# A change to a kernel

A Trainium2 kernel in raw Bass. Each change is traced through the code before it is run; then its result is given, and at the end why.

## The inputs

From the reference program:

~~~python
D_MODEL = 2048
BATCH = 1
SEQ = 256
DEPTH = 2
N_A = DEPTH // 2
N_B = DEPTH - N_A
SSM_WIDTH = D_MODEL
SSM_GROUP = 16
SSM_GROUPS = SSM_WIDTH // SSM_GROUP
SSM_STATE = 64
N_HEADS = 16
N_KV = 4
HPG = N_HEADS // N_KV
HEAD_DIM = D_MODEL // N_HEADS
ATT_WIDTH = N_HEADS * HEAD_DIM
N_BRANCH = 3
CMP_LEN = 32
CMP_STRIDE = 16
SEL_LEN = 64
SEL_TOPK = 16
WINDOW = 512
WIN_QBLOCK = 128
SEL_QCHUNK = 32
SEL_BONUS = 1e3
NEG = -1e30
EPS = 1e-6
DEPTH_2 = 1
GDN_HEADS = 8
GDN_HEAD_DIM = 128
GDN_WIDTH = GDN_HEADS * GDN_HEAD_DIM
GDN_CONV = 4
GDN_CHUNK = 64
MOBA_HEADS = 8
MOBA_HEAD_DIM = 128
MOBA_WIDTH = MOBA_HEADS * MOBA_HEAD_DIM
MOBA_BLOCK = 256
MOBA_TOPK = 3
MOBA_Q_CHUNK = 16
REL_BUCKETS = 32
REL_MAX_DIST = 2048
D_FF = ((8 * D_MODEL // 3 + 255) // 256) * 256
PROJ_SPLITS = (GDN_WIDTH,) * 4 + (GDN_HEADS,) * 2 + (MOBA_WIDTH,) * 3 + (D_MODEL,) * 2
D_PROJ = sum(PROJ_SPLITS)
RMS_EPS = 1e-6
NEG_INF = -1e30
_drawn_inputs = setup_inputs
def setup_inputs(seed=0):
    out = dict(first_inputs(seed))
    for name, value in second_inputs(seed + 1).items():
        if name != "x":
            out[name + "_2"] = value
    return out
def setup_inputs(seed=0):
    import zlib
    import numpy as np
    out = dict(_drawn_inputs(seed))
    spreads = {}
    factors = {'norm_g': 8.0,
     'mod_b': 8.0,
     'ssm_lam_re': 8.0,
     'ssm_b_glu': 8.0,
     'kv_norm_g': 8.0,
     'kv_mod_b': 8.0,
     'cmp_pe': 8.0,
     'cmp_b1': 8.0,
     'cmp_b2': 26.499,
     'q_norm_w_2': 6.084,
     'k_norm_w_2': 5.703}
    for name, (base, spread) in spreads.items():
        noise = np.random.default_rng([zlib.crc32(name.encode()), seed]).standard_normal(out[name].shape)
        drawn = base * np.exp(spread * noise) if base else spread * noise
        out[name] = __import__('jax').numpy.asarray(drawn.astype(out[name].dtype))
    for name, factor in factors.items():
        out[name] = (out[name] * factor).astype(out[name].dtype)
    return out
~~~

## The kernel

This version passes the check below. Parts that the changes do not touch are left out, as marked.

~~~python
import math
from contextlib import ExitStack
import numpy as np
import concourse.bass as bass
import concourse.mybir as mybir
F32 = mybir.dt.float32
ALU = mybir.AluOpType
ACT = mybir.ActivationFunctionType
AX_X = mybir.AxisListType.X
ds = bass.ds
P = 128
T = 256
TT = T // P
D = 2048
KD = D // P
QUARTER = KD // 4
RING = 4
SLOT_COLS = 256
SLOT = KD * SLOT_COLS
# ... lines 20 to 24 left out
GH, CH = 8, 64
# ... lines 26 to 41 left out
for _name, _n in COLS:
    COL[_name] = (sum(n for _, n in COLS[:len(COL)]), _n)
NCOLS = sum(n for _, n in COLS)
CONSTS = [("ident", 128), ("causal", 256), ("cum", 128), ("same", 128), ("decay_neg", 128),
          ("strict", 64), ("cmp_neg", 30), ("cmp_one", 30), ("iota", 256)]
CON = {}
# ... lines 48 to 64 stand in the diff
LBASE = {n: sum(c for _, c in LATE[:k]) for k, (n, _) in enumerate(LATE)}
LCOUNT = dict(LATE)
LSLOTS = sum(c for _, c in LATE)
EARLY = sum(n for _, n in ORDER)
# ... lines 69 to 71 left out
SPLIT_INDEX = {x: m for m, x in enumerate(SPLITS)}
# ... lines 73 to 75 left out
def build(nc, t):
    ctx = ExitStack()
    with ctx:
        def sb(name, shape):
            return ctx.enter_context(nc.sbuf_tensor(name, shape, F32))
        def sem(name):
            return ctx.enter_context(nc.semaphore(name))
        ring = sb("ring", [P, RING, SLOT])
        xT = sb("xT", [P, KD, T])
        hT = sb("hT", [P, KD, T])
        arena = sb("arena", [P, 6 * 4096])
        E = sb("E", [P, 2048])
        W = sb("W", [P, 2048])
# ... lines 89 to 93 left out
        w_gate = sb("w_gate", [P, KD, 48])
        w_beta = sb("w_beta", [P, KD, 16])
# ... lines 96 to 100 left out
        mod = sb("mod", [P, 128])
        gain = sb("gain", [P, KD])
        rstd = sb("rstd", [P, T])
        small = sb("small", [P, 328])
        bank = [ctx.enter_context(nc.psum_tensor(f"bank{k}", [P, 512], F32)) for k in range(RING)]
        aux = ctx.enter_context(nc.psum_tensor("aux", [P, 2048], F32))
        def B(k, lo=0, n=4096):
            return arena[:, 4096 * k + lo:4096 * k + lo + n]
        def tiles(ap):
            return ap.rearrange("p (j n) -> p j n", n=T)
        def col(name, lo=0, n=None):
            o, m = COL[name]
            return cols[:, o + lo:o + lo + (m - lo if n is None else n)]
# ... lines 114 to 116 left out
        ident = cst("ident")
        def A(k, lo=0, n=512):
            return aux[:, 512 * k + lo:512 * k + lo + n]
# ... lines 120 to 123 left out
        SH0, SC0, GT0, KSH, KSC, SH1, SC1, GT1 = (mod[:, 16 * k:16 * k + 16] for k in range(8))
        cols_in = sem("cols_in")
        x_in = sem("x_in")
        x_again = sem("x_again")
        params_in = sem("params_in")
        weights_in = [sem(f"weights_in{k}") for k in range(RING)]
        products = sem("products")
        slot_free = [sem(f"slot_free{k}") for k in range(RING)]
        acc_ready = sem("acc_ready")
        acc_used = sem("acc_used")
        c_ready = sem("c_ready")
# ... lines 135 to 141 stand in the diff
        h_ready = sem("h_ready")
        x_ready = sem("x_ready")
        stored = sem("stored")
        def wait_free(eng, n, r):
            eng.wait_ge(slot_free[n % RING], r + n // RING + 1)
        def wait_landed(eng, n, r):
            eng.wait_ge(weights_in[n % RING], 16 * r + 16 * (n // RING + 1))
        def load(sp, n, r, src):
            dst, from_ = src
            wait_free(sp, n, r)
# ... lines 152 to 159 stand in the diff
                    for x, (n, r) in enumerate(mod_slots(name, i, p)):
                        load(sp, n, r, mod_src(i, 2 * PAIRS[name] + 2 * p + x))
# ... lines 162 to 167 left out
        def tiles_of(name, count=SLOT):
            view = t["t_" + name]
            def src(i, k):
                from_ = view[k:k + 1] if isinstance(i, int) and i == 0 else view[ds(4 * i + k, 1)]
                return (lambda slot: slot[:, 0:count]), from_.rearrange("o p n -> (o p) n")
            return src
        def steps(eng, name, body, count=None):
            count = DENSE[name] if count is None else count
            if count // 4 > 1:
                with eng.Fori(0, count // 4) as i:
                    for k in range(4):
                        body(i, k)
            else:
                for k in range(count - count % 4):
                    body(0, k)
            for k in range(count - count % 4, count):
                body(0, k)
# ... lines 185 to 190 stand in the diff
            wait_landed(pe, n, r)
            wait_free(pe, n, r)
            return n % RING
        def dense(pe, name, act, kd=KD, ready=None):
            def body(i, k):
                s = slot_ready(pe, name, i, k)
                w = ring[:, s, :].rearrange("p (j n) -> p j n", n=SLOT_COLS)
                for f in range(2):
                    for j in range(kd):
                        if ready and k == 0 and f == 0 and j % ready[2] == 0:
                            pe.wait_ge(ready[0], ready[1] + j // ready[2] + 1)
                        last = nc.tensor.matmul(bank[s][:, T * f:T * f + T], w[:, j, P * f:P * f + P], act[:, j, :],
                                                start=j == 0, stop=j == kd - 1)
                last.then_inc(products, 1)
            if name not in TURNS:
                steps(pe, name, body)
                return
            pairs = DENSE[name] // 2
            for m in range(DENSE[name]):
                body(m // 4, m % 4)
# ... lines 211 to 216 stand in the diff
            for f in range(2):
                for j in range(KD):
                    if ready and f == 0 and j % QUARTER == 0:
                        pe.wait_ge(ready[0], ready[1] + j // QUARTER + 1)
                    last = nc.tensor.matmul(bank[s][:, T * f:T * f + T], w[:, j, P * f:P * f + P], act[:, j, :],
                                            start=j == 0, stop=j == KD - 1)
            last.then_inc(products, 1)
        def dense_piece(s, act, first, count):
# ... lines 225 to 229 left out
            if first + count == 2 * KD:
                last.then_inc(products, 1)
        def dense_rows(pe, name, act):
            def body(i, k):
# ... lines 234 to 239 left out
                last.then_inc(products, 1)
# ... lines 241 to 262 left out
        def mod_columns(pe, name, i, k):
            def column(x, f):
                at = 512 * MOD_BANK[name] + 4 * k + 2 * x + f
                return aux[:, slice(8 * i + at, 8 * i + at + 1) if isinstance(i, int) else ds(8 * i + at, 1)]
            pe.wait_ge(acc_ready, 2 * i + TURNS[name] + k + 1)
            for x in range(2):
                for f in range(2):
                    last = nc.tensor.matmul(column(x, f), ACC[name][:, k % 2, x, P * f:P * f + P], ones[:, 0:1],
                                            start=True, stop=True)
            last.then_inc(acc_used, 1)
# ... lines 273 to 280 left out
            nc.vector.tensor_tensor(mod[:, at:at + 16], A(MOD_BANK[name], 0, 16), col("mod_b", at, 16), ALU.add)
            dve.drain()
        def mod_rows(n, out):
            w = ring[:, n % RING, :].rearrange("p (j n) -> p j n", n=SLOT_COLS)
            for a in range(KD // 4):
                for q in range(4):
                    j = 4 * a + q
                    last = nc.tensor.matmul(out[32 * q:32 * q + 32, :], c_act[:, j:j + 1].to_broadcast([P, 32]), w[:, j, :],
                                            start=a == 0, stop=a == KD // 4 - 1)
            last.then_inc(rows_ready_m, 1)
        def mod_row_columns(stage, dst):
            for f in range(2):
                last = nc.tensor.matmul(dst[:, f:f + 1], stage[:, P * f:P * f + P], sel[:], start=True, stop=True)
            last.then_inc(cols_ready, 1)
# ... lines 295 to 302 left out
        def drain_to(act, name, dst, func=ACT.Copy, scale=1.0):
            def body(i, k):
                s = product_ready(act, name, i, k)
                at = slice(2 * k, 2 * k + 2) if isinstance(i, int) else ds(8 * i + 2 * k, 2)
                nc.scalar.activation(dst[:, at, :], bank[s][:].rearrange("p (f n) -> p f n", f=2), func,
                                     scale=scale).then_inc(slot_free[s], 1)
            steps(act, name, body)
        def wait_drained(eng, name):
            n = BASE[name] + COUNT[name] - 1
            eng.wait_ge(slot_free[n % RING], n // RING + 2)
# ... lines 313 to 341 left out
        SUMS = {"out": 1, "o": 2, "out2": 3}
# ... lines 343 to 403 left out
        GAINED = {"o": B(5), "out2": B(3)}
        gained_ready = sem("gained_ready")
        def pe_ahead(pe, name, w, out):
            x, ready = tiles(GAINED[name]), 8 * (SUMS[name] - 2)
# ... lines 408 to 473 left out
        def dve_rstd(dve, k):
            dve.wait_ge(std_ready, k + 1)
            nc.vector.reciprocal(rstd[:], rstd[:])
            dve.drain()
        def dve_modulated(dve, dst, g, scale, shift, r=None, signal=True):
# ... lines 479 to 540 left out
        def late_load(sp, name, k, count=SLOT):
# ... lines 542 to 547 left out
        def late_stream(sp, name, first=0, last=None):
# ... lines 549 to 557 left out
        def late_plain(pe, name, k, act, first=0, count=None, ready=None, rows=False):
# ... lines 559 to 576 left out
        def late_weights(name, k):
            n, half = LBASE[name] + k, late_half(name)
            return late_raw[n % LRING][:, 0:512 * half].rearrange("p (j a f n) -> p a f j n", a=2, f=2, n=P)
        def late_two_sums(name, k):
            m, half = SPLIT_INDEX[name, k], late_half(name)
# ... lines 582 to 592 left out
        def late_split(pe, name, k, x, t_all, halves, first=0, count=None):
            n, m, half = LBASE[name] + k, SPLIT_INDEX[name, k], late_half(name)
            w, (s1, s2) = late_weights(name, k), late_two_sums(name, k)
            t1, t2, t3, t4 = t_all
# ... lines 597 to 658 left out
        def dve_join(dve, name, k, to):
            v, n, m = nc.vector, LBASE[name] + k, SPLIT_INDEX[name, k]
            one, two = late_bank(n)
            dst = to.rearrange("p f n -> p (f n)")
# ... lines 663 to 676 left out
        def dve_half_sums(dve, x, t_all, parts=(0, 1, 2, 3)):
            v = nc.vector
            t1, t2, t3, t4 = t_all
# ... lines 680 to 709 left out
        zc_halves = [B(4, 1024 * q, 1024).rearrange("p (j n) -> p j n", n=P) for q in range(2)] + [h_quarters[0][1], h_halves[1]]
# ... lines 711 to 717 stand in the diff
                             (small[64:128, 0:64], t["log_step"][1:2, :].to_broadcast([64, 64]))):
                sp.dma_start(dst, src).then_inc(cols_in, 16)
            for dst, src in ((con[:, 0:NCON], t["con"]), (xT[:], t["xT"])):
                sp.dma_start(dst, src).then_inc(x_in, 16)
# ... lines 722 to 729 stand in the diff
                sp.dma_start(dst, src).then_inc(params_in, 16)
        def act_start(act):
            for k in range(RING):
                act.nop().then_inc(slot_free[k], 1)
            act.wait_ge(cols_in, 48)
            nc.scalar.activation(c_act[:], col("c"), ACT.Silu).then_inc(c_ready, 1)
        def dve_start(dve):
            nc.vector.memset(ones[:], 1.0)
            nc.vector.memset(eps[:], EPS)
            dve.wait_ge(x_in, 32)
# ... lines 740 to 801 stand in the diff
        dt, mag, turns, c_re, c_im = (small[:, 64 * k:64 * k + 64] for k in range(5))
        mag2 = dt
        t0, t1, t2, t3, t4, t5, t6, t7 = (W[:, 512 + 64 * k:576 + 64 * k] for k in range(8))
# ... lines 805 to 812 left out
        bT_kept = sem("bT_kept")
# ... lines 814 to 824 left out
        k0_ready = sem("k0_ready")
# ... lines 826 to 835 left out
        def dve_ssm_params(dve):
# ... lines 837 to 886 left out
            v.tensor_tensor(t4, t3, c_im, ALU.mult)
            v.tensor_tensor(t5, t2, c_re, ALU.mult)
            dve.drain()
            v.tensor_tensor(t6, t0, t1, ALU.subtract)
            v.tensor_tensor(t7, t4, t5, ALU.add)
# ... lines 892 to 898 stand in the diff
                v.tensor_tensor(g(re), g(x_re), bc(a_re, 2 * CG), ALU.mult)
# ... lines 900 to 905 stand in the diff
                dve.drain()
                v.tensor_tensor(im, im, tmp, ALU.add)
# ... lines 908 to 923 stand in the diff
                    at = slice(32 * (4 * b + k), 32 * (4 * b + k) + 32)
                    last = nc.tensor.matmul(A(2 + m, 32 * b, 32)[32 * k:32 * k + 32, :], BB[2 + m][:, at], c[:, at],
                                            start=True, stop=True)
            if b == SBLOCKS - 1:
# ... lines 928 to 934 stand in the diff
            dve.drain()
# ... lines 936 to 941 left out
        def act_trig(act, b):
# ... lines 943 to 951 left out
            nc.scalar.activation(COS[b % 2], COS[b % 2], ACT.Copy, scale=-2.0, bias=1.0).then_inc(trig_ready, 1)
# ... lines 953 to 960 left out
        def act_ssm(act):
            def finish(b):
                act.wait_ge(ysum_ready, b + 1)
                nc.scalar.activation(u_all[:, b, :], u_all[:, b, :], ACT.Gelu_apprx_tanh).then_inc(y_kept, 1)
            for b in range(SBLOCKS):
# ... lines 966 to 969 left out
                if b % 2:
                    i, k, n, m, row, turn = z_place(b)
# ... lines 972 to 979 stand in the diff
            nc.scalar.activation(B(1), B(1), ACT.Silu).then_inc(z_kept, 1)
        def pe_ssm(pe):
            def inputs(b):
                pe.wait_ge(bu_used, b + 1)
                for r in range(2):
                    for s in range(2):
                        for k in range(4):
                            rows = slice(32 * k, 32 * k + 32)
# ... lines 988 to 991 left out
            def outputs(b):
# ... lines 993 to 998 left out
                for k in range(4):
                    rows = slice(32 * k, 32 * k + 32)
                    nc.tensor.matmul(y[rows, 0:P], K0[rows, 32 * b:32 * b + 32], u_all[rows, b, 0:P], start=True, stop=False)
                for m, (c, z, r) in enumerate(((CA_RE, zc, 0), (CA_RE, zs, 1), (CA_IM, zs, 0), (CA_IM, zc, 1))):
                    for k in range(4):
                        rows, at = slice(32 * k, 32 * k + 32), 32 * (4 * b + k)
                        nc.tensor.matmul(y[rows, 1:P], c[:, at:at + 32], z[:, k, r, 0:P - 1], start=False, stop=m == 3)
                for m, (c, z, r) in enumerate(((C_RE, zc, 0), (C_RE, zs, 1), (C_IM, zs, 0), (C_IM, zc, 1))):
                    for k in range(4):
# ... lines 1008 to 1014 stand in the diff
                    outputs(b - 1)
# ... lines 1016 to 1021 left out
                if b % 2 == 0:
                    if m:
                        old, old_turn = row_place(m - 1)
                        wait_free(pe, old + RING, old_turn)
# ... lines 1026 to 1030 left out
            wait_free(pe, row + RING, turn)
            mod_row_columns(rstd[:], z_rows[:, 256 + 14:256 + 16])
        def dve_turns(dve, b):
            dve.wait_ge(turns_ready, b + 1)
            nc.vector.tensor_scalar(ROUNDED, PH, ROUND, ROUND, ALU.add, ALU.subtract).then_inc(rounded, 1)
        def dve_ssm(dve):
# ... lines 1037 to 1041 left out
            v.nop().then_inc(bu_used, 1)
            dve_turns(dve, 1)
            for b in range(SBLOCKS):
# ... lines 1045 to 1068 left out
                v.tensor_tensor(zc[:, :, 0, :], z[:, :, 0, :], co3, ALU.mult)
                v.scalar_tensor_tensor(zc[:, :, 1, :], z[:, :, 1, :], -1.0, co3, ALU.mult, ALU.mult)
# ... lines 1071 to 1077 stand in the diff
        def pool_ssm(pool):
            g = nc.gpsimd
            def turns_of(b):
# ... lines 1081 to 1087 left out
                g.tensor_tensor(PH, PH, ROUNDED, ALU.subtract).then_inc(frac_ready, 1)
            pool.wait_ge(angle_ready, 1)
            pool.wait_ge(x_in, 32)
            pool.wait_ge(h_ready, 4)
# ... lines 1092 to 1112 left out
            steps(act, "glu", body)
        def dve_glu(dve):
            for s in range(DENSE["glu"]):
# ... lines 1116 to 1121 left out
                dve.wait_ge(slot_free[n % RING], r + n // RING + 2)
# ... lines 1123 to 1139 left out
        vg = W[:, 1024:1536].rearrange("p (b t n) -> p b t n", b=2, t=TT)
        vcg = W[0:NCMP, 1536:1664]
# ... lines 1142 to 1148 stand in the diff
        vc_kept = sem("vc_kept")
        gates_ready = sem("gates_ready")
# ... lines 1151 to 1171 left out
        def act_kv(act):
            drain_to(act, "kv", tiles(B(4)))
            def body(i, k):
                s = product_ready(act, "kvrow", i, k)
                nc.scalar.copy(v_row[:, k // 2, :, SLOT_COLS * (k % 2):SLOT_COLS * (k % 2) + SLOT_COLS],
                               bank[s][:].rearrange("p (t n) -> p t n", t=TT)).then_inc(slot_free[s], 1)
            steps(act, "kvrow", body)
# ... lines 1179 to 1186 left out
        def pe_cmp(pe):
            pe.wait_ge(cmp_ready, 1)
            for k in range(2):
# ... lines 1190 to 1195 left out
                last.then_inc(products, 1)
# ... lines 1197 to 1202 left out
        def act_cmp(act):
            for k in range(2):
                s = product_ready(act, "cmp", 0, k)
                nc.scalar.activation(hid[:, k, :], bank[s][:, 0:60], ACT.Gelu_apprx_tanh,
                                     bias=col("cmp_b1", k, 1)).then_inc(hid_act, 1)
                act.wait_ge(hid_act, k + 1)
                act.nop().then_inc(slot_free[s], 1)
            act.wait_ge(cmp_out, 1)
            nc.scalar.activation(kcT, A(1, 0, 60), ACT.Identity, bias=col("cmp_b2", 0, 1)).then_inc(kc_kept, 1)
        def dve_cmp(dve):
            dve.wait_ge(cmp_out, 1)
            nc.vector.tensor_tensor(vcr.rearrange("p (h d) -> p h d", h=KV),
# ... lines 1215 to 1220 stand in the diff
                    last = nc.tensor.matmul(A(3, T, T)[32 * q:32 * q + 32, :], w_gate[:, k, first:first + 32], hT[:, k, :],
                                            start=j == 0, stop=j == KD // 2 - 1)
# ... lines 1223 to 1231 left out
        def act_gates_raw(act):
            act.wait_ge(gates_summed, 1)
            nc.scalar.copy(gate_rows, A(3, T, T)).then_inc(gates_raw, 1)
# ... lines 1235 to 1245 left out
        def dve_zc(dve):
            nc.vector.tensor_tensor(gate_fold, ident[:, 0:64], ident[:, 64:128], ALU.add).then_inc(folds_ready, 1)
# ... lines 1248 to 1754 left out
        def sp_solve(sp):
# ... lines 1756 to 1762 left out
            src = Ls.rearrange("h c j i -> (h c) (j i)")
            for c in range(4):
                dst = arena[:, 5 * 4096:6 * 4096]
                dst = bass.AP(tensor=dst.tensor, offset=dst[c:c + 1].offset, ap=[[dst.ap[0][0] * 4, 32], [1, 4096]])
# ... lines 1767 to 1882 left out
        def dve_scan(dve):
# ... lines 1884 to 1888 left out
            for h in range(GH):
                dve.wait_ge(h2_staged, h + 1)
                dve.wait_ge(rows_ready, h + 1)
                for f in range(TT):
                    r = slice(P * f, P * f + P)
                    v.tensor_scalar(kbg[:, r], A(0, P * f, P), scal[:, f:f + 1], None, ALU.mult)
                    for c in range(2):
                        half = slice(CH * c, CH * c + CH)
# ... lines 1897 to 1957 left out
        def dve_norms(dve):
# ... lines 1959 to 1967 left out
            for s in range(2):
# ... lines 1969 to 1975 left out
                v.scalar_tensor_tensor(r, r, (q_scaled, col("k_norm"))[s], aux[:], ALU.mult, ALU.mult).then_inc(norm_used, 1)
# ... lines 1977 to 1980 left out
            v.scalar_tensor_tensor(x, x, col("o_norm"), aux[:], ALU.mult, ALU.mult).then_inc(norm_used, 1)
# ... lines 1982 to 1994 left out
        rel_ready = sem("rel_ready")
# ... lines 1996 to 2004 stand in the diff
            sp.wait_ge(head_done, GH + 1)
# ... lines 2006 to 2012 left out
        def sp_bias(sp):
            sp.wait_ge(rel_out, 32)
            sp.wait_ge(norm_sums, 1)
            R = t["scratch_R"]
            sp.dma_start(B(2, 3072, 2 * P), t["flips"]).then_inc(bias_in, 16)
            for f, first, n in ((0, 0, P), (1, P, T)):
                src = bass.AP(tensor=R.tensor, offset=P - P * f, ap=[[1, P], [512, GH], [1, n]])
                sp.dma_start(bias[:, :, first:first + n], src).then_inc(bias_in, 16)
# ... lines 2021 to 2026 left out
        def act_bias(act):
            act.wait_ge(rel_ready, 1)
            nc.scalar.copy(by_dist[0], A(3, 0, T)[0:GH])
            nc.scalar.copy(by_dist[1], A(3, T, T)[0:GH]).then_inc(rel_kept, 1)
# ... lines 2031 to 2158 left out
        HALF = KD // 2
        PAIRED = KF // 2
        CHUNKS = [(0, HALF), (HALF, HALF), (2 * HALF, PAIRED - 2 * HALF)]
# ... lines 2162 to 2187 left out
        def weights(n, half=HALF):
            return ffn_slot[n % FRING][:, 0:4 * half * P].rearrange("p (j a f n) -> p a f j n", a=2, f=2, n=P)
        def sums(n, half=HALF):
            return [x[:, 0:half * P].rearrange("p (j n) -> p j n", n=P) for x in combo[n % 2]]
        def sp_ffn(sp):
            def load(n, from_, half=HALF):
                sp.dma_start(ffn_slot[n % FRING][:, 0:4 * half * P], from_).then_inc(f_in[n % FRING], 16)
# ... lines 2195 to 2205 left out
            with sp.Fori(0, LOOPS_DOWN) as i:
                for r in range(6):
                    first, half = CHUNKS[r % 3]
# ... lines 2209 to 2211 left out
        def pe_products(n, pair, half, x, halves, begins=True, ends=True):
# ... lines 2213 to 2223 left out
        def pe_ffn(pe):
# ... lines 2225 to 2238 left out
            with pe.Fori(0, LOOPS_DOWN) as i:
                for r in range(6):
                    m, c = r // 3, r % 3
                    first, half = CHUNKS[c]
# ... lines 2243 to 2267 left out
        def dve_combos(dve, n, landed, used, half=HALF):
# ... lines 2269 to 2352 left out
        @block.sync
# ... lines 2354 to 2364 stand in the diff
            stream(sp, "kvrow", tiles_of("kvrow"))
            stream(sp, "cmp", tiles_of("cmp"))
            stream_mixed(sp, "q", tiles_of("q"), mod_tiles)
# ... lines 2368 to 2384 left out
            for q in range(4):
                at = slice(QUARTER * q, QUARTER * q + QUARTER)
                sp.wait_ge(x_ready, 1 + 3 * 8 + QUARTER // 2 * (q + 1))
                sp.dma_start(t["out"][:, at, :], xT[:, at, :]).then_inc(stored, 16)
            sp.wait_ge(stored, 16 * 4)
        @block.tensor
# ... lines 2391 to 2397 stand in the diff
            pe_residual(pe, "out", tiles(B(2)), (glu_ready, 0, 2))
            dense(pe, "kv", tiles(B(0)), ready=(h_ready, 4, QUARTER))
            dense_rows(pe, "kvrow", tiles(B(0)))
            pe_cmp(pe)
            dense(pe, "q", hT, ready=(h_ready, 8, QUARTER))
# ... lines 2403 to 2409 left out
            for s in range(LCOUNT["gdn"]):
# ... lines 2411 to 2414 left out
                if s == AHEAD - 1:
                    pe.wait_ge(h_ready, 16)
# ... lines 2417 to 2465 left out
        def _(act):
            act_start(act)
# ... lines 2468 to 2475 stand in the diff
            act_kv(act)
            act_cmp(act)
            drain_to(act, "q", q_all, ACT.Copy, SCALE)
# ... lines 2479 to 2524 left out
        def _(pool):
# ... lines 2526 to 2532 left out
        def _(dve):
            dve_start(dve)
# ... lines 2535 to 2549 stand in the diff
            dve_cmp(dve)
# ... lines 2551 to 2553 left out
            nc.vector.tensor_tensor(gain[:], col("final_g"), col("mix_g"), ALU.mult)
# ... lines 2555 to 2607 left out
def ring_tiles(x, w_qg, w_in, kv):
    def cut(w):
        return w.reshape(-1, P, w.shape[1] // SLOT_COLS, SLOT_COLS).transpose(2, 1, 0, 3).reshape(w.shape[1] // SLOT_COLS, P, -1)
    def part(w, first, name):
        return cut(w[:, first:first + SLOT_COLS * (COUNT | LCOUNT)[name]])
    z_first = D + 48
# ... lines 2614 to 2620 stand in the diff
        "q": cut(w_qg[:, 0:D]), "zc": part(w_qg, z_first, "zc"),
        "zs": zs.reshape(2, 4, 2, P, SLOT).swapaxes(0, 1).reshape(16, P, SLOT),
        "o": cut(x["nsa_w_o"][0]), "gdn": part(w_in, 0, "gdn"), "za": part(w_in, 3072, "za"),
        "qb": part(w_in, 4112, "qb"), "kb": part(w_in, 4112 + D // 2, "kb"), "vb": part(w_in, 6160, "vb"),
# ... lines 2625 to 2629 left out
def lay_out(x):
# ... lines 2631 to 2648 left out
    kv = x["w_kv"].reshape(D, 6, 512)[:, [0, 1, 2, 4, 3, 5]].reshape(D, 3072)
# ... lines 2650 to 2655 left out
    def rows(w):
        return w.reshape(KD, P, -1).swapaxes(0, 1).reshape(P, -1)
# ... lines 2658 to 2668 left out
    out |= {"t_" + n: w for n, w in ring_tiles(x, w_qg, w_in, kv).items()}
# ... lines 2670 to 2685 left out
~~~

## The check

Each version is built for the chip and then run in the instruction-level simulator with its race detector on. The run must end, and the outputs must be finite and agree with the reference within bounds. A version can fail by a data race, a semaphore race, a deadlock, NaN or inf, wrong values, a read of memory that it has not written, or a refusal by the build. The simulator fills memory that was never written with NaN and refuses most reads of bytes that still belong to an earlier tile.

## Change 1, to the kernel above

~~~diff
--- before.py
+++ after.py
@@ -48,17 +48,19 @@
 for _name, _n in CONSTS:
     CON[_name] = (sum(n for _, n in CONSTS[:len(CON)]), _n)
 NCON = sum(n for _, n in CONSTS)
-ORDER = [("mod0", 16), ("u", 16), ("z", 16), ("glu", 16), ("out", 16), ("kv", 16), ("kvrow", 4),
+ORDER = [("mod0", 24), ("u", 8), ("z", 16), ("glu", 16), ("out", 16), ("kv", 16), ("kvrow", 4),
          ("cmp", 2), ("q", 16)]
 BASE = {}
 for _name, _n in ORDER:
     BASE[_name] = sum(n for _, n in ORDER[:len(BASE)])
 COUNT = dict(ORDER)
 MIXED = ("u", "z", "glu", "out", "kv", "q")
-DENSE = {n: 0 if n == "mod0" else c // 2 if n in MIXED else c for n, c in ORDER}
+DENSE = {n: 0 if n == "mod0" else 8 if n == "u" else c // 2 if n in MIXED else c for n, c in ORDER}
 PBASE = {n: sum(DENSE[m] for m, _ in ORDER[:k]) for k, (n, _) in enumerate(ORDER)}
 PAIRS = {"mod0": 0} | {n: 8 + 4 * k for k, n in enumerate(MIXED)}
 ROWS = ("mod0", "z")
+MOD0 = 16
+STEPS = 8
 LATE = [("zc", 8), ("zs", 16), ("o", 8), ("gdn", 12), ("za", 4), ("qb", 4), ("kb", 4), ("vb", 4),
         ("ga", 8), ("gb", 4), ("gb2", 4), ("bra", 8), ("brb", 8), ("out2", 8)]
 LRING = 3
@@ -135,7 +137,6 @@
         sel_ready = sem("sel_ready")
         rows_ready_m = sem("rows_ready_m")
         cols_ready = sem("cols_ready")
-        mod_ready = sem("mod_ready")
         sq_ready = sem("sq_ready")
         ms_ready = sem("ms_ready")
         std_ready = sem("std_ready")
@@ -152,8 +153,40 @@
             sp.dma_start(dst(ring[:, n % RING, :]), from_).then_inc(weights_in[n % RING], 16)
         def stream(sp, name, src):
             steps(sp, name, lambda i, k: load(sp, BASE[name] + k, i, src(i, k)), COUNT[name])
-        def stream_mod0(sp, src):
-            steps(sp, "mod0", lambda i, k: load(sp, BASE["mod0"] + k, i, src(i, k)), COUNT["mod0"])
+        def mod0_slot(m):
+            return 3 * (m // 2) + m % 2, 8 * (m % 2) + m // 2
+        def slice_slot(step):
+            return 3 * step + 2
+        def whole(name, k):
+            return (lambda slot: slot[:, 0:SLOT]), t["t_" + name][k]
+        def stream_mod0(sp):
+            for step in range(STEPS):
+                for m in (2 * step, 2 * step + 1):
+                    n, tile = mod0_slot(m)
+                    load(sp, n, 0, whole("mod", tile))
+                load(sp, slice_slot(step), 0, ((lambda slot: slot[:, 0:SLOT // 2]), t["t_uk"][step]))
+        U_ROOMS = [arena[:, 4096:8192], xT[:].rearrange("p j n -> p (j n)")]
+        u_in = [sem(f"u_in{q}") for q in range(2)]
+        u_drained = sem("u_drained")
+        def sp_u_rest(sp):
+            def dense_load(m):
+                if m == 0:
+                    sp.wait_ge(k0_ready, 1)
+                elif m == 1:
+                    sp.wait_ge(h_steps, STEPS)
+                else:
+                    sp.wait_ge(products, 4 + m - 1)
+                sp.dma_start(U_ROOMS[m % 2], t["t_u"][m]).then_inc(u_in[m % 2], 16)
+            def pair_load(p):
+                for x, (n, r) in enumerate(mod_slots("u", p // 2, p % 2)):
+                    load(sp, n, r, whole("mod", 2 * PAIRS["u"] + 2 * p + x))
+            dense_load(0)
+            pair_load(0)
+            dense_load(1)
+            pair_load(1)
+            for p in (2, 3):
+                dense_load(p)
+                pair_load(p)
         def stream_mixed(sp, name, src, mod_src):
             with sp.Fori(0, COUNT[name] // 8) as i:
                 def rows(p):
@@ -185,6 +218,8 @@
         def place(name, i, k):
             return (BASE[name] + 4 * (k // 2) + 3 * (k % 2), 2 * i) if name in MIXED else (BASE[name] + k, i)
         def mod_slots(name, i, k):
+            if name == "u":
+                return [(BASE[name] + 2 * k + x, i) for x in range(2)]
             return [(BASE[name] + 4 * k + (2 - x if name == "q" else 1 + x), 2 * i) for x in range(2)]
         def slot_ready(pe, name, i, k):
             n, r = place(name, i, k)
@@ -211,6 +246,37 @@
                 if m % 2 == 0 and m:
                     mod_columns(pe, name, (m // 2 - 1) // 2, (m // 2 - 1) % 2)
             mod_columns(pe, name, (pairs - 1) // 2, (pairs - 1) % 2)
+        def pe_u_tile(step, o):
+            w = ring[:, slice_slot(step) % RING, 0:SLOT // 2].rearrange("p (j n) -> p j n", j=2)
+            for j in range(2):
+                last = nc.tensor.matmul(bank[o // 2][:, T * (o % 2):T * (o % 2) + T], w[:, j, P * o:P * o + P],
+                                        hT[:, 2 * step + j, :], start=step == 0 and j == 0 and o % 2 == 0,
+                                        stop=step == STEPS - 1 and j == 1 and o % 2 == 1)
+            if step == STEPS - 1 and o % 2:
+                last.then_inc(products, 1)
+            elif o == 7:
+                last.then_inc(slot_free[slice_slot(step) % RING], 1)
+        def pe_u_rest(pe):
+            for m in range(4):
+                pe.wait_ge(u_in[m % 2], 16 * (m // 2 + 1))
+                pe.wait_ge(u_drained, m + 1)
+                w = U_ROOMS[m % 2].rearrange("p (j n) -> p j n", n=SLOT_COLS)
+                for f in range(2):
+                    for j in range(KD):
+                        last = nc.tensor.matmul(bank[m][:, T * f:T * f + T], w[:, j, P * f:P * f + P], hT[:, j, :],
+                                                start=j == 0, stop=j == KD - 1)
+                last.then_inc(products, 1)
+                if m:
+                    mod_columns(pe, "u", (m - 1) // 2, (m - 1) % 2)
+            mod_columns(pe, "u", 1, 1)
+        def act_u(act, first):
+            for m in range(first, first + 4):
+                act.wait_ge(products, m + 1)
+                if m == 3:
+                    act.nop().then_inc(slot_free[(BASE["u"] - 1) % RING], 1)
+                act.wait_ge(params_in, 16 * N_PARAMS)
+                nc.scalar.activation(u_all[:, 2 * m:2 * m + 2, :], bank[m % 4][:].rearrange("p (f n) -> p f n", f=2),
+                                     ACT.Copy).then_inc(u_drained, 1)
         def dense_slot(pe, name, i, k, act, ready=None):
             s = slot_ready(pe, name, i, k)
             w = ring[:, s, :].rearrange("p (j n) -> p j n", n=SLOT_COLS)
@@ -711,7 +777,7 @@
         bra_halves = four(hT[:].rearrange("p j n -> p (j n)")[:, 0:2048], 4)
         brb_halves = four(hT[:].rearrange("p j n -> p (j n)")[:, 2048:4096], 4)
         ZC_H, ZC_H3, O_H, H_H, H_H3, BRA_H, BRB_H, OUT2_H = range(1, 9)
-        N_PARAMS = 5
+        N_PARAMS = 4
         def sp_start(sp):
             for dst, src in ((cols[:], t["cols"]),
                              (small[0:64, 0:64], t["log_step"][0:1, :].to_broadcast([64, 64])),
@@ -722,8 +788,7 @@
             for dst, name in ((RAW_RE, "b_re"), (RAW_IM, "b_im"), (C_RE, "ssm_c_re"), (C_IM, "ssm_c_im")):
                 sp.dma_start(dst, t[name]).then_inc(ssm_in, 16)
         def sp_params(sp):
-            for dst, src in ((w_gate[:].rearrange("p j n -> p (j n)"), t["w_gate"]),
-                             (w_beta[:].rearrange("p j n -> p (j n)"), t["w_beta"]),
+            for dst, src in ((w_beta[:].rearrange("p j n -> p (j n)"), t["w_beta"]),
                              (cmp_w2[:], t["cmp_w2"].rearrange("k a b -> a k b")),
                              (cmp_b2r, t["cmp_b2v"].to_broadcast([NCMP, P])),
                              (gdn_rows[:], t["gdn_rows"].to_broadcast([P, 16]))):
@@ -740,62 +805,84 @@
             nc.vector.reduce_sum(sel[:], ident.rearrange("p (a b) -> p a b", b=32)[:, :, 0], AX_X).then_inc(sel_ready, 1)
             dve.drain().then_inc(x_ready, 1)
         ROW_STAGE = [W[:, SLOT_COLS * k:SLOT_COLS * k + SLOT_COLS] for k in range(2)]
-        FIRST_TURNED = 8
+        FIRST_TURNED = 3
+        MOD_ROWS = A(0, 0, T)
+        h_steps = sem("h_steps")
         def pe_mod0(pe):
             pe.nop().then_inc(acc_used, 2)
             pe.wait_ge(c_ready, 1)
             pe.wait_ge(sel_ready, 1)
-            for n in range(COUNT["mod0"]):
-                if n > 1:
-                    wait_free(pe, n + RING - 2, 0)
+            def columns(m):
+                n, tile = mod0_slot(m)
+                wait_free(pe, n + RING, 0)
+                mod_row_columns(ROW_STAGE[m % 2], A(1, 2 * tile, 2))
+            def rows(m):
+                n, _ = mod0_slot(m)
                 wait_landed(pe, n, 0)
-                mod_rows(n, bank[n % 2][:, 0:SLOT_COLS])
-                if n:
-                    wait_free(pe, n + RING - 1, 0)
-                    mod_row_columns(ROW_STAGE[(n - 1) % 2], A(1, 2 * n - 2, 2))
-                if n >= FIRST_TURNED:
-                    for b in range(2):
-                        pe_transposed(pe, 2 * (n - FIRST_TURNED) + b)
-            wait_free(pe, n + RING, 0)
-            mod_row_columns(ROW_STAGE[n % 2], A(1, 2 * n, 2))
+                if m == 0:
+                    pe.wait_ge(std_ready, 1)
+                else:
+                    wait_free(pe, mod0_slot(m - 1)[0] + RING, 0)
+                if m // 2 - 1 > FIRST_TURNED or m == 2 * FIRST_TURNED + 3:
+                    pe.wait_ge(bT_kept, 2 * (m - 2 * FIRST_TURNED - 2))
+                mod_rows(n, MOD_ROWS)
+            for m in range(2):
+                rows(m)
+                columns(m)
+            for step in range(STEPS):
+                turned_ = FIRST_TURNED <= step < FIRST_TURNED + 4
+                for half in range(2):
+                    m = 2 * step + 2 + half
+                    if m < MOD0:
+                        rows(m)
+                    if half == 0:
+                        wait_landed(pe, slice_slot(step), 0)
+                        pe.wait_ge(h_steps, step + 1)
+                    for o in range(4 * half, 4 * half + 4):
+                        pe_u_tile(step, o)
+                        if turned_ and o % 4 in (1, 2):
+                            if o % 4 == 1:
+                                wait_free(pe, mod0_slot(m)[0] + RING, 0)
+                            pe_transposed(pe, 4 * (step - FIRST_TURNED) + 2 * half + o % 4 - 1)
+                    if m < MOD0:
+                        columns(m)
             pe.wait_ge(bT_kept, SBLOCKS)
         def act_mod0(act):
-            for n in range(COUNT["mod0"]):
-                if n > 1:
-                    act.wait_ge(cols_ready, n - 1)
-                act.wait_ge(rows_ready_m, n + 1)
-                nc.scalar.copy(ROW_STAGE[n % 2], bank[n % 2][:, 0:SLOT_COLS]).then_inc(slot_free[n % RING], 1)
-                if n >= FIRST_TURNED:
-                    for b in range(2):
-                        act_transposed(act, 2 * (n - FIRST_TURNED) + b)
-        def dve_mod0_bias(dve):
-            dve.wait_ge(cols_ready, COUNT["mod0"])
-            nc.vector.tensor_tensor(mod[:, 0:32], A(1, 0, 32), col("mod_b", 0, 32), ALU.add)
-            dve.drain()
-        def dve_norm0(dve):
-            nc.vector.scalar_tensor_tensor(gain[:], SC0, 1.0, col("norm_g", 0, 16), ALU.add, ALU.mult)
+            for m in range(MOD0):
+                if m > 1:
+                    act.wait_ge(cols_ready, m - 1)
+                act.wait_ge(rows_ready_m, m + 1)
+                nc.scalar.copy(ROW_STAGE[m % 2], MOD_ROWS).then_inc(slot_free[mod0_slot(m)[0] % RING], 1)
+                if FIRST_TURNED <= m // 2 - 1 < FIRST_TURNED + 4:
+                    for x in range(2):
+                        act_transposed(act, 4 * (m // 2 - 1 - FIRST_TURNED) + 2 * (m % 2) + x)
+        def dve_norm0(dve, step):
+            first = 2 * step
+            at = slice(first, first + 2)
+            dve.wait_ge(cols_ready, 2 * step + 2)
+            nc.vector.tensor_tensor(SH0[:, at], A(1, first, 2), col("mod_b", first, 2), ALU.add)
+            nc.vector.tensor_tensor(SC0[:, at], A(1, 16 + first, 2), col("mod_b", 16 + first, 2), ALU.add)
+            dve.drain()
+            nc.vector.scalar_tensor_tensor(gain[:, at], SC0[:, at], 1.0, col("norm_g", first, 2), ALU.add, ALU.mult)
             x4 = xT[:].rearrange("p j (c s) -> p j s c", s=2)
             h4 = hT[:].rearrange("p j (s c) -> p j s c", s=2)
-            r4 = rstd[:].rearrange("p (o c s) -> p o s c", o=1, s=2).to_broadcast([P, QUARTER, 2, P])
-            for q in range(4):
-                at = slice(QUARTER * q, QUARTER * q + QUARTER)
-                nc.vector.tensor_tensor(h4[:, at], x4[:, at], r4, ALU.mult)
-                dve.drain()
-                for j in range(QUARTER * q, QUARTER * q + QUARTER):
-                    last = nc.vector.tensor_scalar(hT[:, j, :], hT[:, j, :], gain[:, j:j + 1], SH0[:, j:j + 1],
-                                                   ALU.mult, ALU.add)
-                last.then_inc(h_ready, 1)
+            r4 = rstd[:].rearrange("p (o c s) -> p o s c", o=1, s=2).to_broadcast([P, 2, 2, P])
+            nc.vector.tensor_tensor(h4[:, at], x4[:, at], r4, ALU.mult)
+            dve.drain()
+            for j in range(first, first + 2):
+                last = nc.vector.tensor_scalar(hT[:, j, :], hT[:, j, :], gain[:, j:j + 1], SH0[:, j:j + 1],
+                                               ALU.mult, ALU.add)
+            last.then_inc(h_steps, 1)
             dve.drain()
         u_all, z_all = tiles(B(0)), tiles(B(1))
-        hflat = hT[:].rearrange("p j n -> p (j n)")
         xflat = xT[:].rearrange("p j n -> p (j n)")
-        RAW_RE, RAW_IM = hflat[:, 0:2048], hflat[:, 2048:4096]
+        RAW_RE, RAW_IM = B(3, 0, 2048), B(3, 2048, 2048)
         BB = [arena[:, 2048 * k:2048 * k + 2048] for k in range(4)]
         BT = arena[:, 2 * 4096:4 * 4096].rearrange("p (b n) -> p b n", n=512)
         C_RE, C_IM, CA_RE, CA_IM = (arena[:, 4 * 4096 + 2048 * k:4 * 4096 + 2048 * k + 2048] for k in range(4))
         Z = [xflat[:, 1024 * k:1024 * k + 1024] for k in range(2)]
         MS, ZC = xflat[:, 2048:3072], xflat[:, 3072:4096]
-        ROUNDED = MS[:, 0:512]
+        ROUNDED = w_gate[:].rearrange("p j n -> p (j n)")[:, 0:512]
         ZS, K0, PH = E[:, 0:1024], E[:, 1024:1536], E[:, 1536:2048]
         NSIN = [W[:, 1024 * k:1024 * k + 512] for k in range(2)]
         COS = [W[:, 1024 * k + 512:1024 * k + 1024] for k in range(2)]
@@ -892,7 +979,7 @@
             dve.drain()
         def dve_ssm_matrices(dve):
             v = nc.vector
-            def scaled(re, im, x_re, x_im, a_re, a_im):
+            def scaled(re, im, x_re, x_im, a_re, a_im, between=None):
                 def g(x):
                     return x.rearrange("p (a n) -> p a n", n=2 * CG)
                 tmp = E[:]
@@ -900,6 +987,8 @@
                 v.tensor_tensor(g(tmp), g(x_im), bc(a_im, 2 * CG), ALU.mult)
                 v.tensor_tensor(g(im), g(x_im), bc(a_re, 2 * CG), ALU.mult)
                 dve.drain()
+                if between:
+                    between()
                 v.tensor_tensor(re, re, tmp, ALU.subtract)
                 dve.drain()
                 v.tensor_tensor(g(tmp), g(x_re), bc(a_im, 2 * CG), ALU.mult)
@@ -908,16 +997,18 @@
                 dve.drain()
             dve.wait_ge(ssm_in, 64)
             scaled(BB[0], BB[1], RAW_RE, RAW_IM, t6, t7)
-            scaled(BB[2], BB[3], RAW_RE, RAW_IM, c_re, c_im)
+            dve_rstd(dve, 0)
+            dve_norm0(dve, 0)
+            scaled(BB[2], BB[3], RAW_RE, RAW_IM, c_re, c_im, lambda: dve_norm0(dve, 1))
             v.nop().then_inc(bb_ready, 1)
-            scaled(CA_RE, CA_IM, C_RE, C_IM, t3, t2)
+            scaled(CA_RE, CA_IM, C_RE, C_IM, t3, t2, lambda: dve_norm0(dve, 2))
         def pe_transposed(pe, b):
             pe.wait_ge(bb_ready, 1)
-            if b > 1:
-                pe.wait_ge(bT_kept, b - 1)
+            if b:
+                pe.wait_ge(bT_kept, b)
             at = slice(P * b, P * b + P)
             for m in range(4):
-                last = nc.tensor.transpose(bank[2 + b % 2][:, P * m:P * m + P], BB[m][:, at], ident)
+                last = nc.tensor.transpose(A(0, P * m, P), BB[m][:, at], ident)
             last.then_inc(bT_ready, 1)
             for m, c in ((0, C_RE), (1, C_IM)):
                 for k in range(4):
@@ -928,7 +1019,7 @@
                 last.then_inc(k0_ready, 1)
         def act_transposed(act, b):
             act.wait_ge(bT_ready, b + 1)
-            nc.scalar.copy(BT[:, b, :], bank[2 + b % 2][:]).then_inc(bT_kept, 1)
+            nc.scalar.copy(BT[:, b, :], A(0)).then_inc(bT_kept, 1)
         def dve_k0(dve):
             dve.wait_ge(k0_ready, 1)
             nc.vector.tensor_copy(K0, A(2))
@@ -972,8 +1063,8 @@
                     s = product_ready(act, "z", i, k)
                     nc.scalar.copy(z_all[:, 2 * m:2 * m + 2, :],
                                    bank[s][:].rearrange("p (f n) -> p f n", f=2)).then_inc(slot_free[s], 1)
-                    act.wait_ge(rows_ready_m, COUNT["mod0"] + m + 1)
-                    act.wait_ge(cols_ready, COUNT["mod0"] + m)
+                    act.wait_ge(rows_ready_m, MOD0 + m + 1)
+                    act.wait_ge(cols_ready, MOD0 + m)
                     nc.scalar.copy(rstd[:], z_rows[:, 0:SLOT_COLS]).then_inc(slot_free[row % RING], 1)
             finish(SBLOCKS - 1)
             act.drain()
@@ -1008,7 +1099,7 @@
                         rows, at = slice(32 * k, 32 * k + 32), 32 * (4 * b + k)
                         last = nc.tensor.matmul(y[rows, P:2 * P], c[:, at:at + 32], z[:, k, r, :], start=m == 0, stop=m == 3)
                 last.then_inc(y_ready, 1)
-            wait_drained(pe, "u")
+            pe.wait_ge(u_drained, 8)
             inputs(0)
             for b in range(SBLOCKS):
                 if b:
@@ -1071,7 +1162,7 @@
                 dve.drain().then_inc(turned, 1)
             finish(SBLOCKS - 1)
         def dve_z_bias(dve):
-            dve.wait_ge(cols_ready, COUNT["mod0"] + 8)
+            dve.wait_ge(cols_ready, MOD0 + 8)
             at = 4 * PAIRS["z"]
             nc.vector.tensor_tensor(mod[:, at:at + 16], z_rows[:, 256:272], col("mod_b", at, 16), ALU.add)
             dve.drain()
@@ -1142,7 +1233,6 @@
         SS, PP, PT = B(5, 1024, 1024), B(5, 2048, 1024), B(5, 3072, 1024)
         mx, rc = small[:, 96:100], small[:, 100:104]
         cmp_ready = sem("cmp_ready")
-        hid_ready = sem("hid_ready")
         hid_act = sem("hid_act")
         cmp_out = sem("cmp_out")
         kc_kept = sem("kc_kept")
@@ -1215,6 +1305,7 @@
                                     A(2)[0:NCMP].rearrange("p (h d) -> p h d", h=KV),
                                     rep(cmp_b2r, KV), ALU.add).then_inc(vc_kept, 1)
         def pe_gates(pe):
+            pe.wait_ge(x_again, 32)
             for j in range(KD // 2):
                 for q in range(4):
                     k, first = j + KD // 2 * (q // 2), 16 * (q % 2)
@@ -1996,9 +2087,7 @@
         rel_kept = sem("rel_kept")
         rel_out = sem("rel_out")
         bias_in = sem("bias_in")
-        bias_ready = sem("bias_ready")
         qkb_ready = sem("qkb_ready")
-        yb_ready = sem("yb_ready")
         mix_ready = sem("mix_ready")
         mSS, mPP, mPT = W[:, 0:1024], W[:, 1024:2048], E[:, 0:1024]
         def sp_rel(sp):
@@ -2354,11 +2443,13 @@
         def _(sp):
             sp_start(sp)
             mod_tiles = tiles_of("mod")
-            stream_mod0(sp, mod_tiles)
+            stream_mod0(sp)
             sp_params(sp)
-            for name in ("u", "z", "glu"):
+            sp_u_rest(sp)
+            for name in ("z", "glu"):
                 stream_mixed(sp, name, tiles_of(name), mod_tiles)
             sp.wait_ge(y_kept, SBLOCKS)
+            sp.dma_start(w_gate[:].rearrange("p j n -> p (j n)"), t["w_gate"]).then_inc(x_again, 16)
             sp.dma_start(xT[:], t["xT"]).then_inc(x_again, 16)
             for name in ("out", "kv"):
                 stream_mixed(sp, name, tiles_of(name), mod_tiles)
@@ -2391,7 +2482,7 @@
         def _(pe):
             pe_mean_square(pe, B(2))
             pe_mod0(pe)
-            dense(pe, "u", hT, ready=(h_ready, 0, QUARTER))
+            pe_u_rest(pe)
             pe_ssm(pe)
             pe.wait_ge(y_kept, SBLOCKS)
             dense(pe, "glu", u_all)
@@ -2468,8 +2559,9 @@
             act_ssm_params(act)
             act_mean_square(act, B(2))
             act_mod0(act)
+            act_u(act, 0)
             act_trig(act, 0)
-            drain_to(act, "u", u_all)
+            act_u(act, 4)
             act_ssm(act)
             act_glu(act)
             act_residual(act, "out", tiles(B(3)), 1)
@@ -2535,15 +2627,15 @@
             dve_ssm_params(dve)
             dve.wait_ge(c_ready, 1)
             dve_ssm_matrices(dve)
-            dve_rstd(dve, 0)
+            for step in range(3, STEPS):
+                dve_norm0(dve, step)
+            nc.vector.nop().then_inc(h_ready, 4)
             dve_k0(dve)
-            dve_mod0_bias(dve)
-            dve_norm0(dve)
             dve_turns(dve, 0)
             dve_mods(dve, "u")
             dve_ssm(dve)
             dve_glu(dve)
-            dve.wait_ge(x_again, 16)
+            dve.wait_ge(x_again, 32)
             dve_residual(dve, "out", tiles(B(3)), GT0)
             dve_norm1(dve)
             dve_cmp_in(dve)
@@ -2614,7 +2706,8 @@
     zs = cut(w_qg[:, z_first + D:z_first + 3 * D])
     return {
         "mod": cut(np.concatenate([x["mod_w"][0], x["kv_mod_w"], x["mod_w"][1]], 1)),
-        "u": cut(x["ssm_w_in"][0][:, 0:D]), "z": cut(x["ssm_w_in"][0][:, D:2 * D]),
+        "uk": x["ssm_w_in"][0][:, 0:D // 2].reshape(STEPS, 2, P, D // 2).transpose(0, 2, 1, 3).reshape(STEPS, P, -1),
+        "u": cut(x["ssm_w_in"][0][:, D // 2:D]), "z": cut(x["ssm_w_in"][0][:, D:2 * D]),
         "glu": cut(x["ssm_w_glu"][0]), "out": cut(x["ssm_w_out"][0]),
         "kv": cut(kv[:, 0:D]), "kvrow": part(kv, D, "kvrow"),
         "cmp": x["cmp_w1"].reshape(2, CMP_LEN, P, P).transpose(0, 2, 1, 3).reshape(2, P, -1),
~~~

### Trace

1. Hunks in order.
   - ORDER: `mod0` 24, `u` 8; DENSE u stays 8; MOD0, STEPS added.
   - `mod_ready` removed.
   - New SP streams: `stream_mod0`, `sp_u_rest`, rooms `arena[:, 4096:8192]` and `xT`, semaphores `u_in`, `u_drained`.
   - `mod_slots` case for u.
   - `pe_u_tile`, `pe_u_rest`, `act_u` on bank[0..3].
   - N_PARAMS 4, `w_gate` load moved.
   - `pe_mod0`, `act_mod0` and `dve_norm0` interleaved; rows and transposes in A(0); `h_steps`.
   - RAW moves to B(3), ROUNDED to `w_gate`.
   - `between` callbacks in `scaled`; one transpose buffer.
   - MOD0 counts for z; `u_drained` wait; unused semaphores removed.
   - `pe_gates` waits `x_again`; engine bodies; host tiles `uk` and `u`.

2. Bases. 24+8 equals 16+16, so z still begins at 32, and PBASE z is still 8. Products: step 7 at o=1,3,5,7 gives 4, `pe_u_rest` gives 4; total 8 agrees.

3. Ring generations. Mods sit at 3s, 3s+1 and the slice at 3s+2. Act frees mods; PE frees slices at o==7 for steps 0..6. Step 7's o==7 takes the products branch, so is slot 23 never freed? `act_u` at m==3 adds the nop on `slot_free[23 % 4]` after products 4. For n=24 SP needs slot_free[0] >= 7: the initial 1 plus n=0,4,8,12,16,20. n=27 needs 7 on slot 3, including the nop. The second u pass uses r=1: n=24 asks for 8. z at 32 asks for 9, matching eight tenants plus one. Closed, provided the omitted `dve_mods` takes its slots from `mod_slots`, as the signature with i and r suggests.

4. Load order, first trips. PE takes n=0,1, then n=3 (rows 2), slice n=2, n=4, then n=6. n=6 needs slot 2 free, released at step 0, o=7. No cycle here.

5. Does DVE reading A(1) collide with PE writing it? DVE step s waits `cols_ready` 2s+2, then reads A(1). PE writes A(1) next in `columns(2s+2)`, placed after `pe.wait_ge(h_steps, step + 1)`. h_steps s+1 follows DVE's reads. Step 0: columns 0,1, DVE reads, h_steps 1, columns(2),(3), cols_ready 4. Step 6: columns 14,15 come after h_steps 7. Closed; PSUM must be guarded per bank, as the Trainium skill's PSUM page says, and this does it.

6. A(0) is shared by rows and transposes. rows(0) waits std_ready 1, after Act has taken the mean square. rows(m) waits for Act's copy of m-1. At step 3, m=8: before transpose 0 PE waits for Act's copy of 8; transpose 1 waits bT_kept 1. rows(9) waits bT_kept 2*(9-8)=2; rows(10) 4; rows(15) 14. Transposes 14,15 follow rows 15. Act order: copy 8, BT 0,1, copy 9, BT 2,3, up to copy 15, BT 14,15; same sequence. Act's copy m waits cols_ready m-1, so columns(m-2) has read the row stage. For m=10 that is columns(8), which PE reaches after transposes 0,1, both served. Closed.

7. u accumulation. Bank o//2 holds o even in columns 0:256 and o odd in 256:512. Only even o at step 0, j=0 has start. Does the odd half add to stale data? The even start clears the bank's bits; the odd half's first write overwrites, then accumulates, the bit behaviour the Trainium skill's PSUM page states. No later start touches these banks, since transposes use A(0) and K0 uses A(2), A(3). Slice width 2048 = 2 x 1024, and `uk` is (8, 128, 2, 1024), row 256s+128j+p, paired with hT 2s+j. Values agree.

8. u rest. `cut` of the last 1024 columns gives 4 tiles [128, 4096]. Room 0 is BB[2], BB[3]; k0_ready follows their last transposes and K0 products. Room 1 is xT, loaded after h_steps 8. m=2 waits products 5, m=3 waits 6, so each room's previous tile is consumed. PE writes bank m only after u_drained m+1. `act_u(4)` writes u_all 8..15. u_all overlays BB[0], BB[1], whose reads precede step 7 on PE.

9. Is there a cycle among Act, DVE and PE? Act: act_u(0), trig 0, act_u(4). Trig 0 needs Pool, Pool needs h_ready 4 and DVE's `dve_turns(0)`; DVE reaches it after h_steps 8 and k0_ready. PE's mod_columns for pair 0 needs DVE mods, after turns. SP issues pair 0 before waiting on h_steps 8, and pair 1 needs only products 4. bb_ready comes after norm step 1, which needs columns 2,3 at PE step 0, before any transpose. Norm step 2 needs columns 4,5 at PE step 1. No cycle.

10. RAW in B(3) overlaps BT blocks 8..15. Act writes BT after bT_ready, after bb_ready, after DVE's drained RAW reads. The squares in B(2) are read by PE before transposes. hT no longer holds RAW, so norm step 0 may write it. Closed.

11. DVE internals. `between()` runs after a drain and touches neither E nor BB, so tmp survives. SC0 is drained before gain, and gain is drained before use. rstd is computed and drained before norm step 0. The nop adding 4 to h_ready follows a drain, keeping the later waits on 8.

12. ROUNDED uses 512 of w_gate's 768 columns. The w_gate DMA waits y_kept, which lies downstream of every frac and trig use. PE reads w_gate only after x_again 32; DVE's wait also rose to 32, so no 16 can be met by either DMA among the printed waits. Any wait on `x_again` in omitted lines is not shown.

13. Could SSM writes to Z, MS, ZC in xT hit room 1 too early? The printed data writes follow PE `inputs`, which follows `u_drained` 8, after all products reading xT. Lines 1037 to 1041 and `act_trig` are omitted. The old bank wait `wait_drained(pe, "u")` is replaced by that same u_drained 8. N_PARAMS counts w_beta, cmp_w2, cmp_b2r, gdn_rows: four.

14. The riskiest access is DVE's read of A(1) beside PE's column products, closed by `pe.wait_ge(h_steps, step + 1)`. Next are A(0)'s double use and xT as a weight room, closed by bT_kept and u_drained. No printed line gives a fault; the remaining doubt is in omitted lines. The forecast is a pass.

Verdict before the run: it passes the check (chance of passing: 80 in 100).

### Result

The version passed the check.

## Why change 1 passed

A near version failed with a data race:

~~~text
PsumBankConflict: PSUM bank conflict (core 0): PE WRITE(aux) and the earlier Activation READ(aux) both use PSUM bank 4, partitions 0-31, and nothing orders them: the earlier instruction is Activation instruction #7 and engine PE is only synchronized with Activation instructions through #6.
Prior Instruction I-11090 : ACT Activation wait:S[ms_ready]>=1 out=[dt.float32@rstd_set:[[256, 128], [1, 256]]] in=[dt.float32@aux_set:[[2048, 128], [1, 256]], dt.float32@eps_set:[[1, 128], [1, 1]], 0.00048828125, 0] func=ActivationFunctionType.Sqrt  update:S[std_ready]++1
[cut]
~~~

From that version to this one:

~~~diff
--- before.py
+++ after.py
@@ -820,5 +820,7 @@
                 n, _ = mod0_slot(m)
                 wait_landed(pe, n, 0)
-                if m:
+                if m == 0:
+                    pe.wait_ge(std_ready, 1)
+                else:
                     wait_free(pe, mod0_slot(m - 1)[0] + RING, 0)
                 if m // 2 - 1 > FIRST_TURNED or m == 2 * FIRST_TURNED + 3:
~~~

The easiest place to break is PSUM bank 4. The change puts the row products in `MOD_ROWS = A(0, 0, T)`, where the passing kernel used `bank[n % 2]`. The mean square is also read there: the message shows Activation reading 256 columns of `aux` into `rstd`, after `ms_ready`, with `update:S[std_ready]++1`.

PE reaches `mod_rows(0)` right after `pe_mean_square`. The copy wait `wait_free(pe, mod0_slot(m - 1)[0] + RING, 0)` exists only for m > 0. The near version had `if m:` and nothing for m = 0, so PE's write met Activation instruction #7 with PE synchronized only through #6. In the passing version `if m == 0: pe.wait_ge(std_ready, 1)` waits for that very read's increment. The printed message names bank 4, partitions 0-31, and the Activation; that the PE write is the first row product is likely, as the message prints no PE instruction id.

The rule comes from the message (one bank and quadrant, two engines, nothing ordering them) and agrees with the PSUM page. Later tenants of A(0) are held by the copy waits and by `bT_kept`, and the new reads of A(1) by `pe.wait_ge(h_steps, step + 1)`. The chip was not run.

The trace in hindsight. Step 6 decided it: it names the `std_ready` wait before `rows(0)`, which is the line the near version lacks, and its counts recompute (`bT_kept` 2, 4 and 14 for rows 9, 10 and 15).

Step 7 is false in "No later start touches these banks": `pe_u_rest` writes bank[0..3] again with `start=j == 0`. Those starts come after `u_drained` m+1, so the sums are already copied.

Step 14 ranks A(1) as riskiest; the near run failed at A(0), which it puts next. Steps 3, 9, 12 and 13 lean on left-out lines (`dve_mods`, the trig waits, other `x_again` waits, the start of `dve_ssm`). The pass settles these doubts for the simulator only.

To carry over. When a change moves matmul outputs into a PSUM bank that an earlier phase still reads from another engine, check the first write of the loop separately: a wait on the previous trip's copy does not cover trip 0.
